# A change to a kernel

A Trainium2 kernel in raw Bass. Each change is traced through the code before it is run; then its result is given, and at the end why.

## The inputs

From the reference program:

~~~python
D_MODEL = 1024
BATCH = 1
SEQ = 256
DEPTH = 1
GLA_HEADS = 4
GLA_DK = 128
GLA_DV = 256
GLA_RANK = 16
GLA_TAU = 16.0
GLA_CHUNK = 64
MOBA_HEADS = 8
MOBA_DH = 64
MOBA_BLOCK = 256
MOBA_TOPK = 3
MOBA_Q_CHUNK = 16
REL_BUCKETS = 32
REL_MAX_DIST = 128
D_FF = 2816
CONV_W = 3
EPS = 1e-6
N_BRANCHES = 2
NEG_INF = -1e30
GLA_QK_W = GLA_HEADS * GLA_DK
GLA_V_W = GLA_HEADS * GLA_DV
MOBA_W = MOBA_HEADS * MOBA_DH
IN_SPLITS = (GLA_QK_W, GLA_QK_W, GLA_V_W, GLA_V_W, GLA_RANK, MOBA_W, MOBA_W, MOBA_W, N_BRANCHES * D_MODEL)
D_IN = 2 * GLA_QK_W + 2 * GLA_V_W + GLA_RANK + 3 * MOBA_W + N_BRANCHES * D_MODEL
D_MIX = D_MODEL
SB_HEADS = 8
SB_HEAD_DIM = 64
SB_WIDTH = SB_HEADS * SB_HEAD_DIM
POOL_WINDOWS = (2, 4, 8, 16)
POOL_GROUPS = len(POOL_WINDOWS)
POOL_WIDTH = D_MIX - SB_WIDTH
POOL_GROUP_DIM = POOL_WIDTH // POOL_GROUPS
IN_PROJ_COLS = 3 * SB_WIDTH + POOL_WIDTH
Q_BLOCK = 128
N_MEM = 256
MEM_HEADS = 4
MEM_HEAD_DIM = D_MODEL // MEM_HEADS
N_EXPERTS = 32
TOP_K = 4
def setup_inputs(seed=0):
    out = dict(first_inputs(seed))
    for name, value in second_inputs(seed + 1).items():
        if name != "x":
            out[name + "_2"] = value
    for name, value in third_inputs(seed + 2).items():
        if name != "x":
            out[name + "_3"] = value
    return out
def setup_inputs(seed=0):
    import zlib
    import numpy as np
    out = dict(_drawn_inputs(seed))
    spreads = {}
    factors = {'g_mem_q_2': 3.033,
     'b_expert_in_2': 5.637,
     'b_expert_out_2': 5.234,
     'l0_ffn1_norm_3': 3.948,
     'l0_a_q_norm_3': 8.0,
     'l0_a_k_norm_3': 8.0,
     'l0_idx_k_norm_3': 4.017,
     'l0_b_q_norm_3': 6.838,
     'l0_b_k_norm_3': 7.09,
     'l0_b_lq1_3': 3.402,
     'l0_b_lk1_3': 4.471,
     'l0_b_subln_3': 5.632,
     'l0_mem_norm_3': 8.0,
     'l0_mem_src_norm_3': 8.0,
     'l0_mem_q_norm_3': 8.0,
     'l0_mem_k_norm_3': 8.0,
     'l0_ffn2_norm_3': 7.668,
     'l1_ffn1_norm_3': 8.0,
     'l1_mix_norm_3': 8.0,
     'l1_c_q_norm_3': 8.0,
     'l1_c_k_norm_3': 8.0,
     'l1_c_rel_bias_3': 2.872,
     'l1_mem_norm_3': 8.0,
     'l1_mem_src_norm_3': 8.0,
     'l1_mem_q_norm_3': 8.0,
     'l1_mem_k_norm_3': 8.0,
     'l1_ffn2_norm_3': 28.255}
    for name, (base, spread) in spreads.items():
        noise = np.random.default_rng([zlib.crc32(name.encode()), seed]).standard_normal(out[name].shape)
        drawn = base * np.exp(spread * noise) if base else spread * noise
        out[name] = jnp.asarray(drawn.astype(out[name].dtype))
    for name, factor in factors.items():
        out[name] = (out[name] * factor).astype(out[name].dtype)
    return out
~~~

## The kernel

This version passes the check below. Parts that the changes do not touch are left out, as marked.

~~~python
import math
from contextlib import ExitStack
import numpy as np
import concourse.bass as bass
from concourse import mybir
F32 = mybir.dt.float32
ALU = mybir.AluOpType
ACT = mybir.ActivationFunctionType
AX_X = mybir.AxisListType.X
P = 128
T = 256
D = 1024
KT = D // P
CH = 4096
SLOTS = 5
# ... lines 16 to 19 left out
LOT = 64
# ... lines 21 to 26 left out
    at, out = 0, {}
# ... lines 28 to 167 left out
        self.filled, self.emptied = filled, emptied
        self.fills, self.of = [0] * 8, {}
    def begin(self, pe, key, bank):
        n = self.fills[bank]
        if n:
            pe.wait_ge(self.emptied[bank], n)
        self.fills[bank] += 1
        self.of[key] = (bank, n)
        return bank
    def skip(self, bank, times):
        self.fills[bank] += times
    def wait_filled(self, eng, key):
        bank, n = self.of[key]
        eng.wait_ge(self.filled[bank], n + 1)
        return bank
    def wait_emptied(self, eng, key):
        bank, n = self.of[key]
        eng.wait_ge(self.emptied[bank], n + 1)
def build(nc, stream, small_d, const_d, onehot_d, x_d, mem2_d, mem3_d, b_down_d, tables_d, out_d):
    n_chunks = stream.shape[0]
    with ExitStack() as ctx:
        def sb(name, cols, parts=P):
            return ctx.enter_context(nc.sbuf_tensor(f"sb_{name}", [parts, cols], F32))
        W = [sb(f"weights{s}", CH) for s in range(SLOTS)]
        X, H, SQ = sb("x", KT * T), sb("h", KT * T), sb("squares", KT * T)
        Q, K, O, R = sb("q", KT * T), sb("k", KT * T), sb("o", KT * T), sb("r", KT * T)
        V = sb("v", 3072)
        A = sb("a", 8192)
        EX, TR = sb("ex", 1024), sb("tr", 1024)
        RSTD, RSTD_X, BOTH_GAINS = sb("rstd", T + 2), sb("rstd_x", T), sb("both_gains", 18)
        ST, SM, REV = sb("stats", 64), sb("softmax_stats", 32), sb("reversal", P)
        NUMS = ctx.enter_context(nc.sbuf_tensor("sb_numbers", [P, 1 + MORE_LOTS], mybir.dt.int32))
        small, const = sb("small", N_SMALL), sb("const", N_CONST)
        PS = [ctx.enter_context(nc.psum_tensor(f"ps{b}", [P, 512], F32)) for b in range(8)]
        sems = {}
        def sem(name):
            if name not in sems:
                sems[name] = ctx.enter_context(nc.semaphore(name))
            return sems[name]
        banks = Banks([sem(f"bank{b}_filled") for b in range(8)], [sem(f"bank{b}_emptied") for b in range(8)])
        loaded = [sem(f"slot{s}_loaded") for s in range(SLOTS + 1)]
# ... lines 209 to 215 left out
        def tile(buf, i, n=1):
            return buf[:, i * T:(i + n) * T]
        def tiles(buf, n, first=0):
# ... lines 219 to 221 left out
        FACTOR, TOKEN_FACTOR = RSTD[:, 0:T], [RSTD[:, T + t:T + t + 1] for t in range(2)]
# ... lines 223 to 227 left out
        MOE_FIRST = 35 + 14
        MOE_CHUNKS = 6
        def full(name, src, gain, dst, eps=eps6):
# ... lines 231 to 239 left out
        def norm_done(eng, name):
            norm_part(eng, name, norm_parts(name) - 1)
# ... lines 242 to 254 left out
        norm(dict(name="n_gla", src=O, n=8, group=2, mat=ones, inv=1 / 256, eps=eps6, gain=gain_of("gla_out"), dst=O))
# ... lines 256 to 260 left out
        norm(dict(name="n_sb", src=O, n=4, group=4, mat=ones, inv=1 / 512, eps=eps5, gain=gain_of("g_sb"), dst=O))
        norm(dict(name="n_pool", src=O[:, 4 * T:], n=4, group=4, mat=ones, inv=1 / 512, eps=eps5,
                  gain=gain_of("g_pool"), dst=O[:, 4 * T:]))
# ... lines 264 to 281 left out
        norm(dict(name="l0_nik", src=R[:, 4 * T:], n=1, group=1, mat=block64, inv=1 / 64, eps=eps6,
                  gain=lambda i: S("idx_k"), dst=R[:, 4 * T:]))
        norm(dict(name="l0_nsub", src=O[:, 4 * T:], n=4, group=1, mat=ones, inv=1 / 128, eps=eps6,
                  gain=gain_of("b_subln", False), dst=O[:, 4 * T:]))
        def half(buf, first, h, lo=0, n=T):
# ... lines 287 to 320 left out
        GLA = dict(EP=A[:, 4096:5120], EN=A[:, 5120:6144], KE=A[:, 6144:7168], KTOK=A[:, 7168:8192],
# ... lines 322 to 344 left out
        PAIR = 2 * LOT
# ... lines 346 to 351 left out
        PAIR_CHUNKS = [(s, c) for c in range(MOE_CHUNKS) for s in range(2)]
# ... lines 353 to 359 left out
        class Lots:
# ... lines 361 to 363 left out
            def sem(self, name):
                return sem(f"{self.tag}_{name}")
            def fill(self, i, bank, k):
                return i * PAIR_FILLS[bank] + (self.base[bank] + k)
            def wait_filled(self, eng, i, fill):
                eng.wait_ge(self.filled[fill[0]], self.fill(i, *fill) + 1)
            def wait_emptied(self, eng, i, fill):
                eng.wait_ge(self.emptied[fill[0]], self.fill(i, *fill) + 1)
        first_lots = Lots("expert", banks.filled, banks.emptied, [0] * 4, loaded, [0] * (SLOTS + 1), released)
        more_lots = Lots("more", [sem(f"more_bank{b}_filled") for b in range(4)],
                         [sem(f"more_bank{b}_emptied") for b in range(4)], [1] * 4,
                         [sem(f"more_slot{i}_loaded") for i in range(SLOTS + 1)], [0] * (SLOTS + 1), sem("more_chunks_released"))
        MORE, MORE_OFF, MORE_POS = O[0:E, 416:448], O[:, 448:464], O[:, 464:468]
# ... lines 377 to 385 stand in the diff
        DOWNS = ["w_down", "l0_ffn1_down", "l0_ffn2_down", "l1_ffn1_down", "l1_ffn2_down"]
        DOWN_BANK = {1: 4, 5: 5, 2: 6, 6: 7, 4: 3, 3: 1, 7: 2}
        ACT_SUMS = [R[:, i * 1024:(i + 1) * 1024] for i in range(2)]
        PARTIAL = [V[:, 2048:2560], V[:, 2560:3072]]
        block = ctx.enter_context(nc.Block())
        @block.tensor
        def _(pe):
            chunk = [0]
            pending = [0]
# ... lines 395 to 401 stand in the diff
                    pending[0] = 0
                    ins.then_inc(released, 1)
                    return None
                return ins
            def next_chunk():
                c = chunk[0]
                chunk[0] += 1
                moe_end = MOE_FIRST + MOE_CHUNKS * E
                if c < MOE_FIRST:
                    slot, nth = c % SLOTS, c // SLOTS
                else:
                    slot = (c - moe_end) % SLOTS
                    nth = (c - moe_end) // SLOTS + loads_before_tail[slot]
                pe.wait_ge(loaded[slot], 16 * (nth + 1))
                last_load[0] = (slot, nth)
                return W[slot]
            def end_chunk():
                pending[0] = 1
# ... lines 420 to 423 left out
            def fm(name, src, chunks, pairs=False, norm=None, between={}):
# ... lines 425 to 491 left out
            def tm(name, src, chunks, cols=512, at=0, between={}):
                for c in range(chunks):
                    w = next_chunk()
                    for t in range(2):
                        b = ring_bank((name, 2 * c + t))
                        for k in range(KT):
                            ins = mm(PS[b][:, 0:cols], src[k][:, t * P:(t + 1) * P],
                                     w[:, k * 512 + at:k * 512 + at + cols], k == 0, k == KT - 1)
                        ins.then_inc(banks.filled[b], 1)
                        if t:
                            end_chunk()
                        if 2 * c + t in between:
                            between[2 * c + t]()
# ... lines 505 to 533 left out
            def late_sums(name):
                b = ring_bank((name, 0))
                pe.wait_ge(sem("squares_summed"), LATE[name] + 1)
                if name == "n_mix":
                    pe.wait_ge(sem("const_loaded"), 16)
                if name != "n_moe":
                    mm(PS[b][:, 0:T], ones, tile(SQ, 0), True, False, True)
                for t in range(2):
                    ins = mm(PS[b][:, T + t:T + t + 1], SQ[:, t * P:(t + 1) * P], ones[:, 0:1],
                             name == "n_moe" and t == 0, True, True)
                ins.then_inc(banks.filled[b], 1)
# ... lines 545 to 561 left out
            def sums(name):
                n = NORMS[name]
                begin_norm(name)
                groups = n["n"] // n["group"]
                for u in range(-(-groups // 2)):
                    b = ring_bank((name, u))
                    for g in range(2 * u, min(2 * u + 2, groups)):
                        for k in range(n["group"]):
                            i = g * n["group"] + k
                            if i % 2 == 0:
                                pe.wait_ge(sem("norm_squares"), squares_number[name] + i // 2 + 1)
                            ins = mm(PS[b][:, (g % 2) * T:(g % 2 + 1) * T], n["mat"],
                                     tile(SQ, g * n["group"] + k), k == 0, k == n["group"] - 1)
                    ins.then_inc(banks.filled[b], 1)
# ... lines 576 to 659 left out
            def seven_products(name, c):
# ... lines 661 to 664 left out
                n_combined = combined_number[name, c] = len(combined_number)
                t1, t2, t4 = COMBINED[c % 2]
                s1, s2, s3, s4 = TOKEN_SUMS
                common, second, fifth, fourth = [banks.begin(pe, (name, part, c), 4 * (c % 2) + i)
                                                 for i, part in enumerate(("common", "second", "fifth", "fourth"))]
                def raw(k_half, n_half):
                    return lambda k, m: w[:, (4 * k_half + k) * 512 + n_half * T + m * P:(4 * k_half + k) * 512 + n_half * T + m * P + P]
                def combined(t):
                    return lambda k, m: t[:, k * T + m * P:k * T + m * P + P]
                def tokens(t_half, k_half):
                    return lambda k: H[:, (4 * k_half + k) * T + t_half * P:(4 * k_half + k) * T + t_half * P + P]
                def summed(s):
                    return lambda k: s[:, k * P:(k + 1) * P]
                def product(b, weights, moving, begins=False, ends=False):
                    for m in range(2):
                        for k in range(4):
                            ins = mm(PS[b][:, m * P:(m + 1) * P], weights(k, m), moving(k), begins and m == k == 0,
                                     ends and k == 3, True)
# ... lines 683 to 689 stand in the diff
                pe.wait_ge(sem("kept"), 3 * g + 1)
                product(common, combined(t2), summed(s2)).then_inc(sem("products"), 1)
                product(fourth, combined(t4), tokens(1, 1), begins=True, ends=True).then_inc(banks.filled[fourth], 1)
                pe.wait_ge(sem("kept"), 3 * g + 2)
                product(fifth, raw(1, 1), summed(s4), ends=True).then_inc(banks.filled[fifth], 1)
                pe.wait_ge(sem("kept"), 3 * g + 3)
                product(common, raw(0, 1), summed(s3), ends=True).then_inc(banks.filled[common], 1)
                end_chunk()
            def down_seven(name, ready):
                for c, tiles_ in enumerate(DOWN_TILES):
                    w = next_chunk()
                    seven_at[name, c] = last_load[0]
                    n_combined = combined_number[name, c] = len(combined_number)
                    half_n, first, last = len(tiles_) // 2, c == 0, c == len(DOWN_TILES) - 1
                    pe.wait_ge(sem(ready), tiles_[-1] + 1)
                    t1, t2, t4 = COMBINED[(c + 1) % 2]
                    s1, s2, s3, s4 = [ACT_SUMS[c % 2][:, i * T:(i + 1) * T] for i in range(4)]
                    def raw(k_half, n_half):
                        at = lambda k, m: (k_half * half_n + k) * D + n_half * 512 + m * P
                        return lambda k, m: w[:, at(k, m):at(k, m) + P]
                    def combined(t):
                        return lambda k, m: t[:, k * 512 + m * P:k * 512 + m * P + P]
                    def tokens(t_half, k_half):
                        at = lambda k: (tiles_[0] + k_half * half_n + k) * T + t_half * P
                        return lambda k: A[:, at(k):at(k) + P]
                    def summed(s):
                        return lambda k: s[:, k * P:(k + 1) * P]
# ... lines 717 to 723 left out
                            pe.wait_ge(sem("combined"), 4 * n_combined + 4)
# ... lines 725 to 1041 left out
                def begin(fill):
                    pe.wait_ge(L.emptied[fill[0]], L.fill(i, *fill))
                    return PS[fill[0]]
                def weights():
                    n = used[0]
                    used[0] += 1
                    slot = moe_order[n % MOE_CHUNKS]
                    pe.wait_ge(L.loaded[slot], (i * 2 + (n // MOE_CHUNKS + L.loaded_base[slot] + 1)) * 16)
                    return moe_slots[slot]
# ... lines 1051 to 1150 left out
            spread(last=True)
            ring[0] = 0
# ... lines 1153 to 1161 stand in the diff
                    for k in range(KT):
                        ins = mm(PS[b][:, 0:T], w[:, k * 512:k * 512 + P], h[k], k == 0, k == KT - 1)
# ... lines 1164 to 1173 left out
                    for u in range(2):
                        banks.wait_emptied(pe, ("iq", u))
                    for t in range(2):
                        for hp in range(0, 4, 2):
                            bs = [banks.begin(pe, ("idx", t, hp + m), 4 + hp + m) for m in range(2)]
                            for j in range(2):
                                for m, b in enumerate(bs):
                                    hh = index_head(hp + m, j)
                                    r0 = 64 * (hh % 2)
                                    ins = mm(PS[b][:, j * T:j * T + (t + 1) * P], half(R, 0, hh, t * P, P),
                                             R[r0:r0 + 64, 4 * T:4 * T + (t + 1) * P], True, True)
                                    if j:
# ... lines 1186 to 1193 stand in the diff
                            bs = [ring_bank(("diff", "logits", i, m)) for m in range(2)]
                            for b in bs:
                                for t in range(2):
                                    mm(PS[b][:, keys(True, t)], REV[:, :], A[:, (8 + i) * 512:(9 + i) * 512][:, keys(True, t)],
# ... lines 1198 to 1213 left out
                        if i >= 2:
                            hh = i - 2
                            values("diff", dict(causal=True, dh=128, v=lambda h_, s: V[:, s * 1024 + 512 + P * h_:s * 1024 + 640 + P * h_]),
                                   hh, tr(hh), lambda: banks.wait_emptied(pe, ("diff", "turned", hh)))
                    sums("l0_nsub")
                    pe.wait_ge(sem("dsa_mask"), 2)
                    softmax_pairs("dsa")
# ... lines 1221 to 1228 stand in the diff
                down(f"{l}_w_out", tiles(O, 8), {1: lambda: pe.wait_ge(sem("subln_scaled"), 1)} if l == "l0" else {},
                     between={1: lambda: sums(f"{l}_nmk")})
# ... lines 1231 to 1233 left out
        def _(act):
            steps = [0]
            def link(ins):
                steps[0] += 1
                ins.then_inc(sem("act_steps"), 1)
                act.wait_ge(sem("act_steps"), steps[0])
            def copy_scaled(key, dst, factor):
                b = banks.wait_filled(act, key)
                act.activation(dst, PS[b][:, :], ACT.Identity, scale=factor).then_inc(banks.emptied[b], 1)
            def copy(key, dst, src=lambda b: PS[b][:, :], func=ACT.Copy, scale=1.0):
                b = banks.wait_filled(act, key)
                act.activation(dst, src(b), func, scale=scale).then_inc(banks.emptied[b], 1)
# ... lines 1246 to 1248 left out
            def copies_v(name, chunks, width, at=0, rounds=None, late=False):
                for c, t in rounds or [(c, t) for c in range(chunks) for t in range(2)]:
                    dst = V[:, t * width + at + c * 512:t * width + at + (c + 1) * 512]
                    if late:
                        copy_scaled((name, 2 * c + t), dst, TOKEN_FACTOR[t])
                    else:
                        copy((name, 2 * c + t), dst)
# ... lines 1256 to 1259 left out
            def squares_only(name, ready):
                n = NORMS[name]
                if last_norm[0]:
                    squares_free(act, last_norm[0])
                last_norm[0] = name
                for part in range(norm_parts(name)):
                    ready(act, part)
                    cols = slice(2 * part * T, min(2 * part + 2, n["n"]) * T)
                    if "first" in n:
                        for i in (2 * part, 2 * part + 1):
                            act.activation(tile(SQ, i), tile(n["src"], i), ACT.Square, scale=n["first"]["gain"](i))
# ... lines 1271 to 1284 stand in the diff
                cols = slice(T if name == "n_moe" else 0, T if name == "n_memkv2" else T + 2)
                act.activation(n.get("factors", RSTD)[:, cols], PS[b][:, cols], ACT.Sqrt, bias=n["eps"],
                               scale=n["inv"]).then_inc(banks.emptied[b], 1)
            def first_root(name):
                n = NORMS[name]
                b = banks.wait_filled(act, (n["first"]["name"], 0))
                act.activation(RSTD_X[:, :], PS[b][:, 0:T], ACT.Sqrt, bias=n["first"]["eps"],
                               scale=n["inv"]).then_inc(banks.emptied[b], 1)
            def token_factors(name):
                act.wait_ge(sem("factors"), LATE[name] + 1)
            def exps(slot, b, causal, factor=None):
                for t in range(2):
                    cols = keys(causal, t)
                    ins = act.activation(ex(slot)[:, cols], PS[b][:, cols], ACT.Exp, bias=stat("nmax", slot)[:, t:t + 1],
                                         scale=factor[:, t:t + 1] if factor is not None else 1.0,
# ... lines 1300 to 1344 left out
            def x_ready(name):
                return lambda eng, part: x_part_added(eng, name, part)
            def swiglu(l, nth, before):
# ... lines 1348 to 1354 left out
                def keep(i, b):
                    act.activation(KEPT[i], PS[b][:, 0:T], ACT.Copy).then_inc(sem("kept"), 1)
# ... lines 1357 to 1362 left out
                for c in range(1, BY_SEVEN):
# ... lines 1364 to 1368 left out
                    act.wait_ge(sem("products"), 3 * g + 1)
# ... lines 1370 to 1372 left out
                    act.wait_ge(sem("products"), 3 * g + 2)
                    if c > 1:
                        banks.wait_emptied(act, (name, "common", c - 1))
# ... lines 1376 to 1378 left out
                    act.wait_ge(sem("products"), 3 * g + 3)
                    if c > 1:
                        banks.wait_emptied(act, (name, "fifth", c - 1))
# ... lines 1382 to 1389 left out
            def memory(l, qn, before):
                name = "mem2" if l == "b2" else f"{l}_mem"
                squares_only(qn, before)
                late_root(qn)
                if l != "b2":
                    squares_only(f"{l}_nmq", x_ready(f"{name}_q"))
                    b = banks.wait_filled(act, (f"{l}_nmq", 0))
# ... lines 1397 to 1402 stand in the diff
                    act.activation(tile(H, i), tile(H, i), ACT.Identity, scale=S(f"{l}_mem_src_norm", i, i + 1)
                                   ).then_inc(sem(f"{l}_mem_scaled"), 1)
            def memory_values(l, t):
                copy_scaled((f"{l}_mem_v", t), V[:, 2048 + t * 512:2048 + (t + 1) * 512], TOKEN_FACTOR_M[t])
            squares_only("n_mix", lambda eng, part: eng.wait_ge(sem("x_loaded"), 16))
            act.wait_ge(sem("const_loaded"), 16)
            late_root("n_mix")
            for t in range(2):
                b = banks.wait_filled(act, ("z", t))
                t1 = GLA["T1"][:, t * 512:(t + 1) * 512]
                link(act.activation(t1, PS[b][:, :], ACT.Abs))
                link(act.activation(t1, t1, ACT.Exp, scale=-1.0))
                act.activation(t1, t1, ACT.Ln, bias=1.0).then_inc(sem("gla_softplus"), 1)
# ... lines 1416 to 1422 left out
            for u in range(2):
                b = banks.wait_filled(act, ("cum", u))
                act.activation(GLA["EP"][:, u * 512:(u + 1) * 512], PS[b][:, :], ACT.Exp, scale=1 / 16).then_inc(sem("gla_exp"), 1)
# ... lines 1426 to 1538 left out
            def before(eng, part):
                banks.wait_filled(eng, ("moe", 3))
                banks.wait_emptied(eng, ("moe", part))
            for l in ("l0", "l1"):
# ... lines 1543 to 1554 stand in the diff
                    squares_only("l0_nik", lambda eng, part: banks.wait_emptied(eng, "ik"))
                    roots("l0_nik")
                    for u in range(2):
                        banks.wait_emptied(act, ("iq", u))
# ... lines 1559 to 1567 left out
                    for i in range(4 + 2):
                        for m in range(2 if i < 4 else 0):
                            act.wait_ge(sem("diff_max"), 2 * i + m + 1)
                            b, _ = banks.of[("diff", "logits", i, m)]
# ... lines 1572 to 1592 left out
        def _(dve):
            steps = [0]
            def link(ins):
                steps[0] += 1
                ins.then_inc(sem("dve_steps"), 1)
                dve.wait_ge(sem("dve_steps"), steps[0])
# ... lines 1599 to 1603 left out
            def norm_out(name):
                n = NORMS[name]
                groups = n["n"] // n["group"]
# ... lines 1607 to 1613 stand in the diff
                                                       op0=ALU.mult, op1=ALU.mult)
                        if i % 2 or i == n["n"] - 1:
                            ins.then_inc(sem("norm_results"), 1)
            def add_part(name, i, scale=1.0):
                b = banks.wait_filled(dve, (name, i))
                dve.scalar_tensor_tensor(out=tile(X, 2 * i, 2), in0=PS[b][:, :], scalar=scale, in1=tile(X, 2 * i, 2),
# ... lines 1620 to 1623 left out
            def late_norm(name, x_part, meanwhile=lambda: None):
# ... lines 1625 to 1690 left out
            def scale_units(name, dst, units, scale=None):
                for u in units:
                    scale_pair((name, u), tile(dst, 2 * u, 2), scale)
# ... lines 1694 to 1734 left out
            def maxima(b, slot, causal):
# ... lines 1736 to 1744 stand in the diff
                    token_steps[0] += 1
                    dve.tensor_tensor(dst, a, b, op).then_inc(done, 1)
                    dve.wait_ge(done, token_steps[0])
            def combine(name, c):
                slot, nth = seven_at[name, c]
                dve.wait_ge(loaded[slot], 16 * (nth + 1))
                part = lambda k, n: W[slot][:, :].rearrange("p (k n) -> p k n", n=512)[:, 4 * k:4 * k + 4, n * T:(n + 1) * T]
                t1, t2, t4 = [t.rearrange("p (k n) -> p k n", n=T) for t in COMBINED[c % 2]]
                combine_parts(part, t1, t2, t4, combined_number[name, c])
            def combine_parts(part, t1, t2, t4, g):
                done = sem("combined")
                dve.tensor_tensor(t1, part(0, 1), part(0, 0), ALU.subtract).then_inc(done, 1)
                dve.tensor_tensor(part(0, 1), part(1, 1), part(0, 1), ALU.subtract).then_inc(done, 1)
                dve.wait_ge(done, 4 * g + 1)
# ... lines 1759 to 1764 stand in the diff
                slot, nth = seven_at[name, c]
                dve.wait_ge(loaded[slot], 16 * (nth + 1))
                weights = W[slot][:, 0:len(tiles_) * D].rearrange("p (k n) -> p k n", n=D)
                t1, t2, t4 = [t[:, 0:half_n * 512].rearrange("p (k n) -> p k n", n=512) for t in COMBINED[(c + 1) % 2]]
                combine_parts(lambda k, n: weights[:, k * half_n:(k + 1) * half_n, n * 512:(n + 1) * 512], t1, t2, t4,
                              combined_number[name, c])
                dve.wait_ge(sem(acts), tiles_[-1] + 1)
                tokens = A[:, tiles_[0] * T:(tiles_[-1] + 1) * T].rearrange("p (k t) -> p k t", t=T)
                part = lambda t, k: tokens[:, k * half_n:(k + 1) * half_n, t * P:(t + 1) * P]
                s1, s2, s3, s4 = [ACT_SUMS[c % 2][:, i * T:i * T + half_n * P].rearrange("p (k t) -> p k t", t=P) for i in range(4)]
                done = sem("acts_summed")
                for dst, a, b, op in ((s1, part(1, 0), part(1, 1), ALU.add), (s2, s1, part(0, 0), ALU.subtract),
                                      (s3, part(0, 0), part(1, 0), ALU.subtract), (s4, part(0, 1), s2, ALU.subtract)):
                    act_steps[0] += 1
                    dve.tensor_tensor(dst, a, b, op).then_inc(done, 1)
                    dve.wait_ge(done, act_steps[0])
# ... lines 1781 to 1818 left out
                def prepare():
                    norm_done(dve, f"{l}_n{nth}")
                    sum_tokens()
                    combine(name, 1)
# ... lines 1823 to 1844 left out
                    dve.wait_ge(sem("kept"), 3 * g + 1)
                    add((name, "second", c), KEPT[0], gates, 0).then_inc(banks.emptied[b], 1)
                    b = banks.wait_filled(dve, (name, "fifth", c))
                    dve.wait_ge(sem("kept"), 3 * g + 3)
# ... lines 1849 to 2180 left out
            first_lots_pair(LAST_PAIR)
# ... lines 2182 to 2193 stand in the diff
                bt = A[:, 0:heads * 512].rearrange("p (h q k) -> p h q k", h=heads, q=2)
                dve.memset(bt[64:128, :, 0, 64:P], NEG).then_inc(sem(f"bias{nb}_masked"), 1)
                dve.memset(bt[64:128, :, 1, 192:T], NEG).then_inc(sem(f"bias{nb}_masked"), 1)
                if l == "l0":
# ... lines 2198 to 2203 stand in the diff
                    link(dve.tensor_scalar(ST[:, 29:30], ST[:, 28:29], -LAMBDA_INIT, None, ALU.add))
                    b = banks.wait_filled(dve, "ik")
                    dve.tensor_tensor(tile(R, 4), PS[b][:, 0:T], FACTOR, ALU.mult).then_inc(banks.emptied[b], 1)
                    b = banks.wait_filled(dve, "iw")
                    for t in range(2):
                        ins = dve.tensor_scalar(IDX_W[:, t * 8:t * 8 + 8], PS[b][:, t * 8:t * 8 + 8], TOKEN_FACTOR[t],
                                                8 ** -0.5 * 0.125, ALU.mult, ALU.mult)
                    ins.then_inc(banks.emptied[b], 1)
                    scale_units("iq", R, [0])
# ... lines 2213 to 2354 left out
        def _(pool):
# ... lines 2356 to 2363 left out
            def load_bias(i, n, ready):
                ready()
                dst = A[:, 0:n * 512].rearrange("p (h q k) -> p h q k", h=n, q=2)
                for t in range(2):
                    src = bass.AP(tensor=tables_d.tensor, offset=i * 16 * TAB + P - P * t, ap=[[1, P], [TAB, n], [1, T]])
                    pool.dma_start(dst[:, :, t, :], src).then_inc(sem(f"bias{i}_loaded"), 16)
# ... lines 2370 to 2376 left out
            pool.dma_start(O[:, :], mem3_d).then_inc(sem("n_mem3_loaded"), 16)
            pool.wait_ge(sem("spread_cleared"), 1)
            pool.dma_start(Y_TOK[0:E, :], b_down_d).then_inc(sem("b_down_loaded"), 16)
            for l in ("l0", "l1"):
# ... lines 2381 to 2389 stand in the diff
def arrays_of(inputs):
    const, onehot = constants()
# ... lines 2392 to 2410 left out
~~~

## The check

Each version is built for the chip and then run in the instruction-level simulator with its race detector on. The run must end, and the outputs must be finite and agree with the reference within bounds. A version can fail by a data race, a semaphore race, a deadlock, NaN or inf, wrong values, a read of memory that it has not written, or a refusal by the build. The simulator fills memory that was never written with NaN and refuses most reads of bytes that still belong to an earlier tile.

## Change 1, to the kernel above

~~~diff
--- before.py
+++ after.py
@@ -377,9 +377,15 @@
         MORE_OH, MORE_W, MORE_E = O[0:E, 768:816], O[0:E, 816:832], O[0:E, 832:848]
         def index_head(pair, j):
             return 4 * (pair // 2) + pair % 2 + 2 * j
-        SCORE, LEFT, LAM = A[:, 6144:6656], A[:, 6656:7168], A[:, 7168:7296]
+        SCORE, LEFT, LAM = A[:, 6144:6656], A[:, 6656:7168], R[:, 5 * T:5 * T + 128]
         COMBINED = [(Q[:, 0:1024], Q[:, 1024:2048], K[:, 0:1024]), (K[:, 1024:2048], O[:, 0:1024], O[:, 1024:2048])]
         TOKEN_SUMS, KEPT = [V[:, i * 512:(i + 1) * 512] for i in range(4)], [V[:, (8 + i) * T:(9 + i) * T] for i in range(4)]
+        PROJECTED = [("q", 1), ("k", 0), ("k", 1), ("v", 0), ("v", 1)]
+        FOUR_SPARE = [O[:, 0:1024], O[:, 1024:2048], V[:, 2048:3072], EX[:, :]]
+        SUMS_AT = {"l0": A[:, 6144:8192], "l1": R[:, 0:2048]}
+        PROJECT_KEPT = [TR[:, i * T:(i + 1) * T] for i in range(4)]
+        def project_buffers(i):
+            return [FOUR_SPARE[(3 * i + j) % 4] for j in range(3)]
         BY_SEVEN = FT // 2
         seven_at, seven_number, combined_number = {}, {}, {}
         DOWN_TILES = [range(4 * c, 4 * c + 4) for c in range(4)] + [range(16, 18), range(18, 22)]
@@ -395,7 +401,7 @@
             ring = [0]
             norm_count, squares_count = [0], [0]
             half_used = [None]
-            last_load, sevens = [None], [0]
+            last_load, sevens, token_sets = [None], [0], [0]
             def mm(out, lhsT, rhs, start, stop, skip=False):
                 ins = pe.matmul(out, lhsT, rhs, start=start, stop=stop, skip_group_check=skip)
                 if pending[0]:
@@ -683,7 +689,55 @@
                     return ins
                 product(common, raw(0, 0), tokens(0, 0), begins=True).then_inc(sem("products"), 1)
                 if c == 1:
-                    pe.wait_ge(sem("tokens_summed"), 4 * (g // (BY_SEVEN - 1) + 1))
+                    token_sets[0] += 1
+                    pe.wait_ge(sem("tokens_summed"), 4 * token_sets[0])
+                pe.wait_ge(sem("combined"), 4 * n_combined + 4)
+                product(fifth, combined(t1), summed(s1), begins=True).then_inc(sem("products"), 1)
+                product(second, raw(1, 0), tokens(0, 1), begins=True, ends=True).then_inc(banks.filled[second], 1)
+                pe.wait_ge(sem("kept"), 3 * g + 1)
+                product(common, combined(t2), summed(s2)).then_inc(sem("products"), 1)
+                product(fourth, combined(t4), tokens(1, 1), begins=True, ends=True).then_inc(banks.filled[fourth], 1)
+                pe.wait_ge(sem("kept"), 3 * g + 2)
+                product(fifth, raw(1, 1), summed(s4), ends=True).then_inc(banks.filled[fifth], 1)
+                pe.wait_ge(sem("kept"), 3 * g + 3)
+                product(common, raw(0, 1), summed(s3), ends=True).then_inc(banks.filled[common], 1)
+                end_chunk()
+            def project_seven(l, i):
+                part, c = PROJECTED[i]
+                name, by_token = f"{l}_{part}", part == "v"
+                g = sevens[0]
+                sevens[0] += 1
+                w = next_chunk()
+                seven_at[name, c], seven_number[name, c] = last_load[0], g
+                n_combined = combined_number[name, c] = len(combined_number)
+                t1, t2, t4 = project_buffers(i)
+                s1, s2, s3, s4 = [SUMS_AT[l][:, j * 512:(j + 1) * 512] for j in range(4)]
+                common, fifth, second, fourth = [banks.begin(pe, (name, role, c), 4 + j if i % 2 == 0 else 7 - j)
+                                                 for j, role in enumerate(("common", "fifth", "second", "fourth"))]
+                def raw(k_half, n_half):
+                    at = lambda k: (4 * k_half + k) * 512 + n_half * T
+                    return lambda k: w[:, at(k):at(k) + T]
+                def combined(t):
+                    return lambda k: t[:, k * T:(k + 1) * T]
+                def tokens(t_half, k_half):
+                    at = lambda k: (4 * k_half + k) * T + t_half * P
+                    return lambda k: H[:, at(k):at(k) + P]
+                def summed(s):
+                    return lambda k: s[:, k * P:(k + 1) * P]
+                def product(b, weights, moving, begins=False, ends=False):
+                    if by_token:
+                        for k in range(4):
+                            ins = mm(PS[b][:, 0:T], moving(k), weights(k), begins and k == 0, ends and k == 3, True)
+                        return ins
+                    for m in range(2):
+                        for k in range(4):
+                            ins = mm(PS[b][:, m * P:(m + 1) * P], weights(k)[:, m * P:(m + 1) * P], moving(k),
+                                     begins and m == k == 0, ends and k == 3, True)
+                    return ins
+                product(common, raw(0, 0), tokens(0, 0), begins=True).then_inc(sem("products"), 1)
+                if i == 0:
+                    token_sets[0] += 1
+                    pe.wait_ge(sem("tokens_summed"), 4 * token_sets[0])
                 pe.wait_ge(sem("combined"), 4 * n_combined + 4)
                 product(fifth, combined(t1), summed(s1), begins=True).then_inc(sem("products"), 1)
                 product(second, raw(1, 0), tokens(0, 1), begins=True, ends=True).then_inc(banks.filled[second], 1)
@@ -1153,9 +1207,14 @@
             for l in ("l0", "l1"):
                 swiglu(l, 1)
                 begin_norm(f"{l}_nmix")
-                fm(f"{l}_q", h, 2, norm=f"{l}_nmix", between={0: lambda: late_sums(f"{l}_nmix")})
-                fm(f"{l}_k", h, 2, between={0: lambda: sums(f"{l}_nq")})
-                tm(f"{l}_v", h, 2, between={0: lambda: sums(f"{l}_nk")})
+                fm(f"{l}_q", h, 1, norm=f"{l}_nmix", between={0: lambda: late_sums(f"{l}_nmix")})
+                project_seven(l, 0)
+                project_seven(l, 1)
+                sums(f"{l}_nq")
+                project_seven(l, 2)
+                project_seven(l, 3)
+                sums(f"{l}_nk")
+                project_seven(l, 4)
                 if l == "l0":
                     w = next_chunk()
                     b = ring_bank("ik")
@@ -1186,8 +1245,8 @@
                                         ins.then_inc(banks.filled[b], 1)
                     norm_done(pe, "l0_nq")
                     norm_done(pe, "l0_nk")
-                    for u in range(4):
-                        banks.wait_emptied(pe, ("l0_v", u))
+                    for c in range(2):
+                        banks.wait_emptied(pe, ("l0_v", "common", c))
                     pe.wait_ge(sem("bias1_masked"), 2)
                     for i in range(4 + 2):
                         if i < 4:
@@ -1221,8 +1280,8 @@
                     banks.wait_emptied(pe, ("dsa", "out", 3))
                 else:
                     norm_done(pe, "l1_nk")
-                    for u in range(4):
-                        banks.wait_emptied(pe, ("l1_v", u))
+                    for c in range(2):
+                        banks.wait_emptied(pe, ("l1_v", "common", c))
                     pe.wait_ge(sem("bias2_masked"), 2)
                     softmax_pairs("band", lambda p: layer_memory_half(l, p - 2) if 2 <= p <= 9 else None)
                     banks.wait_emptied(pe, ("band", "out", 7))
@@ -1271,14 +1330,19 @@
                         act.activation(R[:, cols], n["src"][:, cols], ACT.Square).then_inc(sem("norm_squares"), 1)
                     else:
                         act.activation(SQ[:, cols], n["src"][:, cols], ACT.Square).then_inc(sem("norm_squares"), 1)
-            def roots(name):
+            def logs_and_exps():
+                act.add_instruction(mybir.InstLoadActFuncSet(act_func_set_id=6, name=nc.get_next_instruction_name(),
+                                                             engine=mybir.EngineType.Activation, ins=[], outs=[]))
+            def roots(name, units=None):
                 n = NORMS[name]
                 groups = n["n"] // n["group"]
-                for u in range(-(-groups // 2)):
+                logs_and_exps()
+                for u in range(-(-groups // 2)) if units is None else units:
                     g = min(2, groups - 2 * u)
                     b = banks.wait_filled(act, (name, u))
-                    act.activation(tile(SQ, 2 * u, g), PS[b][:, 0:g * T], ACT.Sqrt, bias=n["eps"],
-                                   scale=n["inv"]).then_inc(banks.emptied[b], 1)
+                    sums_ = tile(SQ, 2 * u, g)
+                    link(act.activation(sums_, PS[b][:, 0:g * T], ACT.Ln, bias=n["eps"], scale=n["inv"]))
+                    act.activation(sums_, sums_, ACT.Exp, scale=-0.5).then_inc(banks.emptied[b], 1)
             def late_root(name):
                 n = NORMS[name]
                 b = banks.wait_filled(act, (name, 0))
@@ -1397,6 +1461,33 @@
                     act.activation(RQ, PS[b][:, 0:8], ACT.Sqrt, bias=NORMS[f"{l}_nmq"]["eps"],
                                    scale=1.0).then_inc(banks.emptied[b], 1)
                 softmax(name)
+            def project_kept(l, i, meanwhile=lambda: None):
+                part, c = PROJECTED[i]
+                name, g = f"{l}_{part}", seven_number[f"{l}_{part}", c]
+                last_part, last_c = PROJECTED[i - 1]
+                def keep(j, b, ins_sem):
+                    if part == "v":
+                        ins = act.activation(PROJECT_KEPT[j], PS[b][:, 0:T], ACT.Identity, scale=TOKEN_FACTOR[(0, 1, 0, 1)[j]])
+                    else:
+                        ins = act.activation(PROJECT_KEPT[j], PS[b][:, 0:T], ACT.Copy)
+                    ins.then_inc(ins_sem, 1)
+                def last_read(role):
+                    if i:
+                        banks.wait_emptied(act, (f"{l}_{last_part}", role, last_c))
+                common, _ = banks.of[name, "common", c]
+                fifth, _ = banks.of[name, "fifth", c]
+                act.wait_ge(sem("products"), 3 * g + 1)
+                last_read("second")
+                keep(0, common, sem("kept"))
+                act.wait_ge(sem("products"), 3 * g + 2)
+                last_read("common")
+                keep(1, fifth, sem("kept"))
+                meanwhile()
+                act.wait_ge(sem("products"), 3 * g + 3)
+                last_read("fifth")
+                keep(2, common, sem("kept"))
+                fourth = banks.wait_filled(act, (name, "fourth", c))
+                keep(3, fourth, banks.emptied[fourth])
             def memory_gains(l):
                 act.wait_ge(sem(f"{l}_mem_loaded"), 16)
                 for i in range(KT):
@@ -1543,12 +1634,17 @@
                 swiglu(l, 1, before)
                 squares_only(f"{l}_nmix", x_ready(f"{l}_ffn1_down"))
                 late_root(f"{l}_nmix")
-                squares_only(f"{l}_nq", x_ready(f"{l}_q"))
+                project_kept(l, 0)
+                project_kept(l, 1)
+                squares_only(f"{l}_nq", lambda eng, part: banks.wait_emptied(eng, (f"{l}_q", part)) if part < 2 else
+                             eng.wait_ge(sem(f"{l}_q_scaled"), part - 1))
+                project_kept(l, 2)
                 roots(f"{l}_nq")
-                squares_only(f"{l}_nk", x_ready(f"{l}_k"))
-                copies_v(f"{l}_v", 2, 1024, rounds=[(0, 0)], late=True)
-                roots(f"{l}_nk")
-                copies_v(f"{l}_v", 2, 1024, rounds=[(0, 1), (1, 0), (1, 1)], late=True)
+                token_factors(f"{l}_nmix")
+                project_kept(l, 3)
+                squares_only(f"{l}_nk", lambda eng, part: eng.wait_ge(sem(f"{l}_k_scaled"), part + 1))
+                project_kept(l, 4, lambda: roots(f"{l}_nk", (0, 1)))
+                roots(f"{l}_nk", (2, 3))
                 if l == "l0":
                     act.wait_ge(sem("lam_sums"), 1)
                     act.activation(ST[:, 24:26], ST[:, 22:24], ACT.Exp).then_inc(sem("lam_exp"), 1)
@@ -1607,7 +1703,6 @@
                 for u in range(-(-groups // 2)):
                     banks.wait_emptied(dve, (name, u))
                     g = min(2, groups - 2 * u)
-                    link(dve.reciprocal(tile(SQ, 2 * u, g), tile(SQ, 2 * u, g)))
                     for i in range(2 * u * n["group"], (2 * u + g) * n["group"]):
                         ins = dve.scalar_tensor_tensor(out=n["dst"][:, i * T:(i + 1) * T], in0=n["src"][:, i * T:(i + 1) * T],
                                                        scalar=n["gain"](i), in1=tile(SQ, i // n["group"]),
@@ -1736,9 +1831,9 @@
                 for t in range(2):
                     ins = dve.tensor_reduce(stat("max", slot)[:, t:t + 1], PS[b][:, keys(causal, t)], AX_X, ALU.max)
                 link(ins)
-            def sum_tokens():
+            def sum_tokens(sums_=TOKEN_SUMS):
                 part = lambda t, k: H[:, :].rearrange("p (k t) -> p k t", t=T)[:, 4 * k:4 * k + 4, t * P:(t + 1) * P]
-                s1, s2, s3, s4 = [s.rearrange("p (k t) -> p k t", t=P) for s in TOKEN_SUMS]
+                s1, s2, s3, s4 = [s.rearrange("p (k t) -> p k t", t=P) for s in sums_]
                 done = sem("tokens_summed")
                 for dst, a, b, op in ((s1, part(1, 0), part(1, 1), ALU.add), (s2, s1, part(0, 0), ALU.subtract),
                                       (s3, part(0, 0), part(1, 0), ALU.subtract), (s4, part(0, 1), s2, ALU.subtract)):
@@ -1759,6 +1854,52 @@
                 dve.tensor_tensor(t2, part(1, 1), t1, ALU.subtract).then_inc(done, 1)
                 dve.wait_ge(done, 4 * g + 3)
                 dve.tensor_tensor(t4, part(1, 0), t2, ALU.subtract).then_inc(done, 1)
+            def project_combine(l, i):
+                part, c = PROJECTED[i]
+                slot, nth = seven_at[f"{l}_{part}", c]
+                dve.wait_ge(loaded[slot], 16 * (nth + 1))
+                quarter = lambda k, n: W[slot][:, :].rearrange("p (k n) -> p k n", n=512)[:, 4 * k:4 * k + 4, n * T:(n + 1) * T]
+                t1, t2, t4 = [t.rearrange("p (k n) -> p k n", n=T) for t in project_buffers(i)]
+                done, g, n = sem("combined"), seven_number[f"{l}_{part}", c], combined_number[f"{l}_{part}", c]
+                dve.tensor_tensor(t1, quarter(0, 1), quarter(0, 0), ALU.subtract).then_inc(done, 1)
+                dve.tensor_tensor(quarter(0, 1), quarter(1, 1), quarter(0, 1), ALU.subtract).then_inc(done, 1)
+                dve.wait_ge(done, 4 * n + 1)
+                if i:
+                    dve.wait_ge(sem("products"), 3 * g - 1)
+                dve.tensor_tensor(t2, quarter(1, 1), t1, ALU.subtract).then_inc(done, 1)
+                dve.wait_ge(done, 4 * n + 3)
+                if i:
+                    dve.wait_ge(sem("products"), 3 * g)
+                dve.tensor_tensor(t4, quarter(1, 0), t2, ALU.subtract).then_inc(done, 1)
+            def project_out(l, i):
+                part, c = PROJECTED[i]
+                name, buf = f"{l}_{part}", {"q": Q, "k": K, "v": V}[part]
+                g = seven_number[name, c]
+                by_tile = lambda ap: ap.rearrange("p (m t) -> p m t", m=2)
+                def out(role, kept, t, n):
+                    b, _ = banks.of[name, role, c]
+                    if part == "v":
+                        at = t * 1024 + c * 512 + n * T
+                        return dve.scalar_tensor_tensor(out=V[:, at:at + T], in0=PS[b][:, 0:T], scalar=TOKEN_FACTOR[t],
+                                                        in1=PROJECT_KEPT[kept], op0=ALU.mult, op1=ALU.add)
+                    return dve.tensor_tensor(by_tile(tile(buf, 4 * c + 2 * n, 2))[:, :, t * P:(t + 1) * P],
+                                             by_tile(PS[b][:, 0:T]), by_tile(PROJECT_KEPT[kept]), ALU.add)
+                b = banks.wait_filled(dve, (name, "second", c))
+                dve.wait_ge(sem("kept"), 3 * g + 1)
+                out("second", 0, 0, 0).then_inc(banks.emptied[b], 1)
+                b = banks.wait_filled(dve, (name, "fifth", c))
+                dve.wait_ge(sem("kept"), 3 * g + 3)
+                out("fifth", 2, 0, 1).then_inc(banks.emptied[b], 1)
+                b = banks.wait_filled(dve, (name, "common", c))
+                banks.wait_emptied(dve, (name, "fourth", c))
+                out("common", 3, 1, 0)
+                out("common", 1, 1, 1).then_inc(banks.emptied[b], 1)
+                banks.wait_emptied(dve, (name, "common", c))
+                if part != "v":
+                    factor = FACTOR.unsqueeze(1).broadcast_to([P, 2, T])
+                    for n in range(2):
+                        unit = by_tile(tile(buf, 4 * c + 2 * n, 2))
+                        dve.tensor_tensor(unit, unit, factor, ALU.mult).then_inc(sem(f"{name}_scaled"), 1)
             def down_sums(name, c, acts):
                 tiles_ = DOWN_TILES[c]
                 half_n = len(tiles_) // 2
@@ -2182,12 +2323,17 @@
             x_part = x_added_part("moe")
             for l in ("l0", "l1"):
                 swiglu(l, 1, x_part)
-                late_norm(f"{l}_nmix", seven_added(f"{l}_ffn1_down", 0.5))
-                scale_units(f"{l}_q", Q, range(4))
-                scale_units(f"{l}_k", K, [0])
+                def prepare():
+                    norm_done(dve, f"{l}_nmix")
+                    sum_tokens([SUMS_AT[l][:, j * 512:(j + 1) * 512] for j in range(4)])
+                    project_combine(l, 0)
+                late_norm(f"{l}_nmix", seven_added(f"{l}_ffn1_down", 0.5), prepare)
+                scale_units(f"{l}_q", Q, range(2))
+                for i in range(3):
+                    project_combine(l, i + 1)
+                    project_out(l, i)
                 norm_out(f"{l}_nq")
-                scale_units(f"{l}_k", K, range(1, 4))
-                norm_out(f"{l}_nk")
+                project_combine(l, 4)
                 nb = {"l0": 1, "l1": 2}[l]
                 heads = {"l0": T5_HEADS, "l1": BAND_HEADS}[l]
                 dve.wait_ge(sem(f"bias{nb}_loaded"), 32)
@@ -2198,6 +2344,10 @@
                     dve.tensor_tensor(LAM[:, 0:64], S("lam", 0, 64), S("lam", 64, 128), ALU.mult)
                     link(dve.tensor_tensor(LAM[:, 64:128], S("lam", 128, 192), S("lam", 192, 256), ALU.mult))
                     dve.tensor_reduce(ST[:, 22:24], LAM.rearrange("p (a b) -> p a b", a=2), AX_X, ALU.add).then_inc(sem("lam_sums"), 1)
+                project_out(l, 3)
+                norm_out(f"{l}_nk")
+                project_out(l, 4)
+                if l == "l0":
                     dve.wait_ge(sem("lam_exp"), 1)
                     link(dve.tensor_tensor(ST[:, 28:29], ST[:, 25:26], ST[:, 24:25], ALU.subtract))
                     LAMBDA_INIT = 0.8 - 0.6 * math.exp(-0.3 * 0)
@@ -2381,9 +2531,8 @@
                 n = {"l0": 1, "l1": 2}[l]
                 load_bias(n, {"l0": T5_HEADS, "l1": BAND_HEADS}[l],
                           lambda: banks.wait_filled(pool, (f"{l}_ffn1_down", 3)))
-                for name, units in (("iq", 2),) if l == "l0" else (("l1_v", 4),):
-                    for u in range(units):
-                        banks.wait_filled(pool, (name, u))
+                for key in [("iq", 0), ("iq", 1)] if l == "l0" else [("l1_v", "common", 1)]:
+                    banks.wait_filled(pool, key)
                 pool.dma_start(H[:, :], mem3_d).then_inc(sem(f"{l}_mem_loaded"), 16)
             x_added(pool, "l1_ffn2_down")
             store()
~~~

### Trace

1. Hunks in order.
 - LAM moves to R[1280:1408]. New names: four spare buffers (O low, O high, V[2048:3072], EX), sums in A[6144:8192] (l0) or R[0:2048] (l1), and kept tiles in TR.
 - `token_sets` replaces the division in the `tokens_summed` wait.
 - `project_seven` is added on banks 4 to 7, with `products`, `kept` and `combined`.
 - The layer loop on PE runs one `fm` chunk, then five sevens around `sums` of nq and nk.
 - Two PE waits on v become waits on `common`.
 - `roots` becomes Ln, then Exp with -0.5, with a table load.
 - `project_kept` is added on ACT, and ACT's order changes.
 - The reciprocal leaves `norm_out`.
 - `sum_tokens` takes buffers; `project_combine` and `project_out` are added on DVE.
 - DVE's order changes, and Pool waits on ("l1_v","common",1).

2. Token and seven counters. Each swiglu takes BY_SEVEN-1 = 10 sevens, and each layer now adds 5, so `g // 10` would drift. `token_sets` adds one per c == 1 and one per i == 0, and DVE adds 4 increments per `sum_tokens`. The counts match. `kept` gets three from `project_kept` (j = 0, 1, 2; j = 3 goes to `emptied`), `products` gets three per seven, and `combined` gets four. The global forms 3*g and 4*n stay aligned.

3. Arithmetic. common = A00·B00 = P1. fifth starts as s1·t1 = P5. common then adds s2·t2, giving U2. fifth adds s4·B11, and common adds s3·(B11-B01), giving U3. The outputs are second+kept0 = P1+P2 for (0,0), fifth+kept2 = P5+P3+U2 for (0,1), common+kept3 = U3+A11·(B10-T2) for (1,0), and common+kept1 = U3+P5 for (1,1). These are the Winograd sums. For v, kept factors (0,1,0,1) match the token halves 0, 1, 0, 1 that use them, and PSUM is scaled by `TOKEN_FACTOR[t]` in the same instruction.

4. Start flags. In the feature-major case only m = k = 0 starts. The Trainium skill's PSUM page says that `first_mm` clears the written bits of the whole bank on the quadrants written, so m = 1 overwrites at k = 0 and adds afterwards. Output is 256 fp32 columns in one bank. By token, lhsT is [P,128] and rhs is [P,256], both legal.

5. Spare buffers, indices (3i+j)%4: i=0: 0,1,2; i=1: 3,0,1; i=2: 2,3,0; i=3: 1,2,3; i=4: 0,1,2. Does t2 of i+1 overwrite t1 of i while PE reads it? `products >= 3*g-1` is the previous seven's fifth product, its only reader on PE. t4 overwrites the old t2 after `products >= 3*g`. t1 of i+1 takes t4 of i-1. `project_out(i-1)` runs earlier on DVE and waits for the fourth bank to be emptied and common to be filled, so that read is over. For i = 4, out(2) is likewise earlier.

6. Kept tiles. keep(0) waits for `second` emptied, keep(1) for `common`, and keep(2) for `fifth`. keep(3) overwrites the tile read by `out("common", 3, 1, 0)`; the earlier wait on `common` emptied covers it, that increment sitting on the following DVE instruction in a strict FIFO queue.

7. Banks. Even i uses common 4, fifth 5, second 6, fourth 7; odd i uses common 7, fifth 6, second 5, fourth 4. Each gets one filled and one emptied. ACT reads common after `products` 3g+1, while PE is on fifth, and PE returns to common only after `kept` 3g+1. ACT reads fifth before `kept` 3g+2 lets PE back. No two engines share a bank.

8. Deadlock, middle trip. PE finishes seven 1, then `sums(nq)` needs squares. ACT has done kept 1 and waits for q parts 0 and 1 emptied and `q_scaled` 1 and 2, all given by `scale_units` range(2) and out(0). nq fills four ring banks, and ACT empties them only after kept 2, which needs seven 2 on PE. Can seven 2's `begin` on banks 4 to 7 meet an nq fill? That depends on `ring_bank`, which is left out. The index products' explicit banks beside ring-bank logits are consistent with a ring on 0 to 3, but do not prove it. This remains the main unseen condition.

9. Later trips, given a ring apart from 4 to 7. DVE does combine 3, out 2, then `norm_out(nq)`, which needs roots after kept 2; kept 2 needs only out 1. combine 4 needs seven 3's third product, which needs keep(0) of seven 3, which needs out 2. Satisfied. out 3 precedes `norm_out(nk)`. roots(nk) units 0 and 1 sit inside kept 4 and units 2 and 3 after it; kept 4 waits only for reads by out 3, not out 4. The chain is acyclic. `k_scaled` reaches 4 from out 1 and out 2, matching parts 0 to 3.

10. Same-engine hazards on DVE. `project_out` writes a unit and then multiplies it in place; `banks.wait_emptied(dve, (name, "common", c))` stands between, after the last writer. `norm_out` lost a linked reciprocal. Its SQ operand now comes from ACT's Exp, whose increment is the `emptied` awaited. Its K source was covered by `k_scaled`, then squares, sums and roots.

11. `roots`. Exp reads what Ln wrote, and `link` puts a wait between. exp(-0.5·ln(ms+eps)) is the reciprocal root, so removing the reciprocal is consistent. The Trainium skill's activation page describes a set holding both exp and ln. That id 6 selects it is not shown. Other consumers of `roots` in omitted lines are not visible.

12. Overlaps in memory. 12 bias heads would occupy A[0:6144] (the diff logits index up to (9+3)*512), and the 22 activation tiles A[0:5632]; l0's sums start at 6144. LAM would collide there, hence R[1280:1408], past ik's tile 4 and iq's tiles 0 to 3. l1's sums in R follow ffn1_down's last read of ACT_SUMS, through x and nmix. v writes V[0:2048], clear of spare V[2048:3072]. TR and EX users precede the layer's x sums.

13. Moved reads. H is reloaded in l1 after v's common 1 is filled, PE's last H product; DVE's sums were awaited through `tokens_summed`. PE's value reads wait for `common` emptied, the last v write of each chunk on DVE. `lam_sums` is given before out 3 and ACT waits after roots(nk); DVE takes `lam_exp` after out 4.

14. Weighing: no printed line gives a fault. The riskiest new access is t2 and t4 reusing the previous seven's buffers, closed by `dve.wait_ge(sem("products"), 3 * g - 1)` and `3 * g`. The residual risks are the unseen ring and unseen users of `roots`. The forecast is a pass.

Verdict before the run: it passes the check (chance of passing: 77 in 100).

### Result

The version passed the check.

## Why change 1 passed

A near version deadlocked:

~~~text
DeadlockException: Deadlock detected!
simulate(): machine quiescent with 7 timeline(s) still parked — deadlock:
  Core 0: PE waits for DVE, DVE waits for ACT, ACT waits for PE.
  The program has branches, so an instruction said to be still to come may never run.
  Core 0: PE is stuck at I-4519 (EventSemaphore, just before kernel.py:406): bank5_emptied (Sem113) is 24 and must be >= 25. DVE I-13393 (TensorScalarPtr, kernel.py:1883) would add 1, but comes 3 instructions after I-13387, where DVE is stuck; 42 more instructions would add to it.
[cut]
~~~

From that version to this one:

~~~diff
--- before.py
+++ after.py
@@ -2345,12 +2345,12 @@
                     link(dve.tensor_tensor(LAM[:, 64:128], S("lam", 128, 192), S("lam", 192, 256), ALU.mult))
                     dve.tensor_reduce(ST[:, 22:24], LAM.rearrange("p (a b) -> p a b", a=2), AX_X, ALU.add).then_inc(sem("lam_sums"), 1)
+                project_out(l, 3)
+                norm_out(f"{l}_nk")
+                project_out(l, 4)
+                if l == "l0":
                     dve.wait_ge(sem("lam_exp"), 1)
                     link(dve.tensor_tensor(ST[:, 28:29], ST[:, 25:26], ST[:, 24:25], ALU.subtract))
                     LAMBDA_INIT = 0.8 - 0.6 * math.exp(-0.3 * 0)
                     link(dve.tensor_scalar(ST[:, 29:30], ST[:, 28:29], -LAMBDA_INIT, None, ALU.add))
-                project_out(l, 3)
-                norm_out(f"{l}_nk")
-                project_out(l, 4)
-                if l == "l0":
                     b = banks.wait_filled(dve, "ik")
                     dve.tensor_tensor(tile(R, 4), PS[b][:, 0:T], FACTOR, ALU.mult).then_inc(banks.emptied[b], 1)
~~~

The easiest place to break is DVE's order late in layer `l0`. ACT issues `lam_exp` only after `project_kept(l, 4, ...)` and `roots(f"{l}_nk", (2, 3))`. Both `project_kept(l, 4)` and PE's `project_seven(l, 4)` need the reads in `project_out(l, 3)`. The passing code puts `project_out(l, 3)`, `norm_out(f"{l}_nk")` and `project_out(l, 4)` before `dve.wait_ge(sem("lam_exp"), 1)`.

The near version has the wait first. PE stops at `bank5_emptied`, which is 24 and must reach 25. In `project_seven(l, 4)` bank 5 is `fifth`, and seven 3 had used bank 5 as `second`. Its release is the `scalar_tensor_tensor` in `project_out(l, 3)`, a match for the TensorScalarPtr I-13393 behind the stuck I-13387. DVE is then likely at the `lam_exp` wait, and ACT likely at `act.wait_ge(sem("products"), 3 * g + 1)` for seven 4. The message gives PE, DVE, ACT, PE as the cycle but not those two waits.

The deciding rule comes from the code: each of these queues issues in order, so a wait must not precede the release that its own producer needs.

On a chip. No chip run of this version is shown, and a pass in the simulator leaves that open.

The trace in hindsight. The forecast was right. Steps 9 and 13 decided it. Step 9 has "kept 4 waits only for reads by out 3", and step 13 places the `lam_exp` wait after out 4. They were never joined: step 13 does not say that ACT's `lam_exp` itself depends on out 3, and step 14 named the reuse of t2 and t4 as riskiest. One detail is wrong: step 13 calls the product that fills v's `common` PE's last H product, but that product reads `summed(s3)`. The last one to read H is `fourth` with `tokens(1, 1)`, earlier in the same queue, so the wait still covers it. Recounted: the buffer triples for i = 0 to 4, and `3 * g - 1` as the previous seven's second `products` increment, both hold.

Steps 8 and 9 rested on the unprinted `ring_bank`, step 11 on table set 6, and step 12 partly on unseen users of TR and EX. The pass settles `ring_bank` and the users of TR and EX, for the checker only.

To carry over. When a change moves bank releases on one engine near a wait for another engine, follow what that other engine needs before it gives the increment, and check that none of those releases stands behind the wait.
